# A change to a kernel

A Trainium2 kernel in Tile. Each change is traced through the code before it is run; then its result is given, and at the end why.

## The inputs

From the reference program:

~~~python
D_MODEL = 2048
BATCH = 1
SEQ = 256
DEPTH = 2
CTX_LEN = 256
GRID_W = 64
N_MOD = 6
NORM_EPS = 1e-6
NEG_INF = -1e30
ATTN_HEAD_DIM = 128
ATTN_Q_HEADS = (D_MODEL // 2) // ATTN_HEAD_DIM
ATTN_KV_HEADS = max(1, ATTN_Q_HEADS // 4)
ATTN_GROUP = ATTN_Q_HEADS // ATTN_KV_HEADS
WINDOW = 128
ATTN_BLOCK = 128
ROPE_THETA = 10000.0
GDN_HEAD_DIM = 128
GDN_HEADS = (D_MODEL // 2) // GDN_HEAD_DIM
GDN_CONV = 5
DELTA_CHUNK = 64
N_DIR = 2
FOURIER_GROUPS = 8
FOURIER_GROUP_DIM = D_MODEL // FOURIER_GROUPS
FFN_HIDDEN = -(-(8 * D_MODEL) // (3 * 256)) * 256
ATTN_W = ATTN_Q_HEADS * ATTN_HEAD_DIM
KV_W = ATTN_KV_HEADS * ATTN_HEAD_DIM
GDN_W = GDN_HEADS * GDN_HEAD_DIM
IN_SPLITS = (ATTN_W, KV_W, KV_W, 3 * GDN_W, GDN_W, N_DIR * GDN_HEADS, N_DIR * GDN_HEADS)
IN_WIDTH = sum(IN_SPLITS)
IN_OFFSETS = tuple(int(o) for o in np.cumsum(IN_SPLITS)[:-1])
MIX_WIDTH = ATTN_W + GDN_W
kernel_name = 'hybrid_swa_gdn_fourier_dit_trunk'
~~~

The reference program's inputs, by name, type and shape:

~~~text
x: float32 [1, 256, 2048]
c: float32 [1, 2048]
ctx: float32 [1, 256, 2048]
c_ctx: float32 [2048]
w_ada: float32 [2, 2048, 12288]
b_ada: float32 [2, 12288]
g_pre_mix: float32 [2, 2048]
g_post_mix: float32 [2, 2048]
g_pre_ffn: float32 [2, 2048]
g_post_ffn: float32 [2, 2048]
w_in: float32 [1, 2048, 5664]
w_conv: float32 [1, 5, 3072]
attn_sink: float32 [1, 8]
gdn_a_log: float32 [1, 2, 8]
gdn_dt_bias: float32 [1, 2, 8]
gdn_norm: float32 [1, 128]
w_out_mix: float32 [1, 2048, 2048]
w_fourier: float32 [1, 2048, 2048]
w_gate: float32 [2, 2048, 5632]
w_up: float32 [2, 2048, 5632]
w_down: float32 [2, 5632, 2048]
~~~

## The kernel

This version passes the check below. Parts that the changes do not touch are left out, as marked.

~~~python
import math
from contextlib import ExitStack
import numpy as np
import concourse.bass as bass
import concourse.tile as tile
from concourse import mybir
from concourse._compat import with_exitstack
F32 = mybir.dt.float32
F32R = mybir.dt.float32r
BF16 = mybir.dt.bfloat16
AF = mybir.ActivationFunctionType
ALU = mybir.AluOpType
AX = mybir.AxisListType
P = 128
D = 2048
KC = D // P
SEQ = 256
HID = 5632
NJ = HID // 512
JA = 6
EPS = 1e-6
HD = 128
NEG = -1.0e30
SQ = HD ** -0.5
AHEAD = 1
YS = 1.2
XT = {}
HP0 = 0
NTU = 4
KL = 1
NKO = 6
NKG = 6
NKF = 2
NKD = 1
DY = 2
FAHEAD = 6
YF = 18
ORATE = 4.0
F0RATE = 3.9
FRATE = 0
F1RATE = 10.0
LD1 = 3
LD2 = 4
LD3 = 3
LD4 = 6
YSUB = 3
MAN = False
MAN2 = True
GATE = 0
YEV = 1.3
YSQ = 2.5
YH1 = 2
YH2 = 3
PSPLIT = 0.25
NACT = 2
MSHARE = 1.0
MRATE = 4.3
WHO = 'ddddddddgpgdgpgdgggdgdpggdpggpddgdgdgpddgpddgpddgpdpggpdggpdgpdd'
PRE = (1, 1, 2, 3)
XE = 3
RING0 = '4Ara'
RING = 'roa'
SK_EV = 2
SK_M = 1
SK_P = 2
@with_exitstack
def trunk(ctx: ExitStack, tc: tile.TileContext, a: dict, dbg=None, stop=None):
    nc = tc.nc
    if dbg is None:
        dbg = lambda name, ap: None
    sb = ctx.enter_context(tc.tile_pool(name="sb", bufs=1))
    ps = ctx.enter_context(tc.tile_pool(name="ps", bufs=1, space=bass.MemoryType.PSUM))
    dr = ctx.enter_context(tc.tile_pool(name="dr", bufs=2, space=bass.MemoryType.DRAM))
    uid = [0]
    def T(shape, tag, bufs, dt=F32):
        uid[0] += 1
        return sb.tile(list(shape), dt, tag=tag, bufs=bufs, name=f"{tag}_{uid[0]}")
    def C(shape, name, dt=F32):
        return sb.tile(list(shape), dt, tag=name, bufs=1, name=name)
    def big(shape, dt=F32):
        return T(shape, "S16", 4, dt)
    def t4(shape, dt=F32):
        return T(shape, "T4", 2, dt)
    def kch(shape, dt=F32):
        return T(shape, "KCH", 2, dt)
    def ktok(shape, dt=F32):
        return T(shape, "KTOK", 1, dt)
    def vtok(shape, dt=F32):
        return T(shape, "VTOK", 1, dt)
    def zt(shape, dt=F32):
        return T(shape, "ZT", 4, dt)
    def at(shape, dt=F32):
        return T(shape, "A", 2, dt)
    def qch(shape, dt=F32):
        return T(shape, "QCH", 2, dt)
    def e2(shape, dt=F32):
        return T(shape, "E2", 3, dt)
    def c2(shape, dt=F32):
        return T(shape, "C2", 3, dt)
    def acc():
        uid[0] += 1
        return ps.tile([P, 512], F32, tag="acc", bufs=4, name=f"acc_{uid[0]}")
    def sm():
        uid[0] += 1
        return ps.tile([P, 512], F32, tag="sm", bufs=4, name=f"sm_{uid[0]}")
    clock = [0.0]
    def mm(out, l, r, start, stop):
        clock[0] += max(64, int(np.prod(r.shape[1:]))) * (4 if r.dtype == F32 else 1) / 2400.0
        nc.tensor.matmul(out, l, r, start=start, stop=stop)
    def col(n):
        return T([P, 8], "col", 10)[:, 0:n]
    V = nc.vector
    S = nc.scalar
    def split(hi, lo, src):
        S.activation(hi, src, AF.Copy)
        V.tensor_sub(lo, src, hi.bitcast(F32))
    pace = [0.0, 0.0]
    latest = []
    nload = [0]
    def every(us):
        pace[:] = [us, clock[0] + us]
    held = []
    def in_order(on):
        if held:
            held.pop().__exit__(None, None, None)
        if on:
            held.append(tc.manual_schedule(engines={mybir.EngineType.DVE}))
            held[0].__enter__()
    pool_share = [0, 0]
    ahead = []
    seq = []
    def load_w(src, n=1024):
        if not seq and not ahead:
            return load_w1(src, n)
        while seq and len(ahead) < 1 + AHEAD:
            nxt = seq.pop(0)
            ahead.append(load_w1(*nxt) if isinstance(nxt, tuple) else load_w1(nxt))
        return ahead.pop(0)
    def split_strip(srcs, tags, last):
        n = len(tags) // 2
        return [(s_, 1024, tags[2 * i:2 * i + 2]) if i < n else s_ for i, s_ in enumerate(srcs)] + \
            list(srcs[n:len(srcs) - last])
    def load_w1(src, n=1024, keep=()):
        nload[0] += 1
        raw = T([P, 1024], "araw", 2) if pace[1] and not pace[0] and nload[0] % 5 > 2 else T([P, 1024], "raw", 3)
        nc.sync.dma_start(raw[:, :n], src)
        out = []
        for c in range(0, n, 512):
            w = min(512, n - c)
            if keep:
                both = keep[c // 512]([P, 2, 512], F32R)
                hi, lo = both[:, 0], both[:, 1]
            else:
                hi = T([P, 512], "whi", 4, F32R)
                lo = T([P, 512], "wlo", 4, F32R)
            S.activation(hi[:, :w], raw[:, c:c + w], AF.Copy)
            pool_share[1] += pool_share[0]
            eng = V
            if pool_share[1] >= 1.0:
                pool_share[1] -= 1.0
                eng = nc.gpsimd
            eng.tensor_sub(lo[:, :w], raw[:, c:c + w], hi[:, :w].bitcast(F32))
            out.append((hi, lo))
            latest[:] = [lo]
        return out
    ident = C([P, P], "ident")
    nc.sync.dma_start(ident, a["k_ident"])
    c2c = C([P, KC, 2], "c2c")
    nc.sync.dma_start(c2c, a["c_cols"])
    xt = big([P, 2, D])
    ct = big([P, 2, D])
    identb = C([P, P], "identb", BF16)
    V.tensor_copy(identb, ident)
    ones = C([P, P], "ones")
    nc.gpsimd.memset(ones, 1.0)
    epsc = C([P, 1], "epsc")
    nc.gpsimd.memset(epsc, EPS)
    tri = T([P, 2, P], "K1", 3)
    nc.gpsimd.dma_start(tri, a["k_tri"])
    maskd = []
    for d in range(2):
        m = C([P, P], f"mask{d}", BF16)
        V.tensor_scalar(m, tri[:, d, :], -1.0, -NEG, ALU.add, ALU.mult)
        maskd.append(m)
    selr = C([36, 4, P], "selr", F32R)
    sel32 = T([P, 512], "E2", 3)[0:36].rearrange("p (q f) -> p q f", q=4)
    nc.gpsimd.dma_start(sel32, a["k_sel"])
    V.tensor_copy(selr, sel32)
    rowhl = C([36, 512], "rowhl", F32R)
    V.tensor_scalar_mul(rowhl, sel32.rearrange("p q f -> p (q f)"), 0.0)
    mc = C([P, 2, 6, KC], "mc")
    bada = C([P, 2, 6, KC], "bada")
    nc.gpsimd.dma_start(bada, a["b_ada"])
    gains = C([P, 4, 2, KC], "gains")
    nc.gpsimd.dma_start(gains, a["gains"])
    wconv = C([P, 24, 5], "wconv")
    nc.gpsimd.dma_start(wconv, a["w_conv"])
    off16 = C([P, 32], "off16")
    nc.gpsimd.dma_start(off16, a["k_off16"])
    dy = dr.tile([2, 2, 8, 4, 32, 32], F32, tag="dy", name="dy", bufs=1)
    zero = T([P, 512], "C2", 3)
    nc.gpsimd.memset(zero, 0.0)
    for i in range(2):
        nc.gpsimd.dma_start(dy[i].rearrange("d e b r c -> (d e b) (r c)").rearrange("a (b c) -> (a b) c", b=2), zero)
    smallr = C([P, 3, 16], "smallr")
    nc.gpsimd.dma_start(smallr, a["smallr"].partition_broadcast(P))
    gnorm = C([P, 1], "gnorm")
    nc.gpsimd.dma_start(gnorm, a["gnorm"])
    def bcast_cols(dst, cols):
        n = len(cols)
        for q in range(0, n, 4):
            p = sm()
            m = min(4, n - q)
            for i in range(m):
                mm(p[:, i * P:(i + 1) * P], cols[q + i].to_broadcast([P, P]), ident, True, True)
            S.activation(dst(q, m), p[:, 0:m * P], AF.Copy)
    S.activation(c2c, c2c, AF.Silu)
    cb = C([P, 2, 1024], "cb")
    ccb = [ktok([P, 1024]), vtok([P, 1024])]
    bcast_cols(lambda q, m: cb.rearrange("p h f -> p (h f)")[:, q * P:(q + m) * P],
               [c2c[:, k, 0:1] for k in range(KC)])
    bcast_cols(lambda q, m: ccb[q // 8][:, (q % 8) * P:(q % 8 + m) * P],
               [c2c[:, k, 1:2] for k in range(KC)])
    def ada_dot(w, rows, dst, junk):
        V.scalar_tensor_tensor(out=junk, in0=w, scalar=1.0, in1=rows, op0=ALU.mult,
                               op1=ALU.mult, accum_out=dst)
    def ada_units():
        n = 0
        for l in range(2):
            for m in range(2 if l == 0 else 0, 6):
                ac = T([P, KC, 2], "adaacc", 2)
                for k in range(KC):
                    for h in range(2):
                        raw = T([P, 1024], "araw", 2)
                        if GATE and pace[0]:
                            nc.gpsimd.tensor_copy(raw[:, 0:1], latest[0][:, 0:1].bitcast(F32))
                        nc.sync.dma_start(raw, a["ada_d"][n, h])
                        ada_dot(raw, cb[:, h], ac[:, k, h:h + 1], raw)
                        if k == KC - 1 and h == 1:
                            V.tensor_reduce(out=mc[:, l, m], in_=ac, op=ALU.add, axis=AX.X)
                            V.tensor_tensor(out=mc[:, l, m], in0=mc[:, l, m], in1=bada[:, l, m], op=ALU.add)
                        yield
                    n += 1
    ada_it = ada_units()
    ada_n = [0]
    def bg(n):
        for _ in range(n):
            if ada_n[0] < 320:
                next(ada_it)
                ada_n[0] += 1
    def ada_until(mods):
        bg(max(0, 32 * mods - ada_n[0]))
    def rstd(ssq, n, dim, eng=V):
        r = col(n)
        v = col(n)
        eng.tensor_scalar(v, ssq, 1.0 / dim, EPS, ALU.mult, ALU.add)
        S.activation(r, v, AF.Sqrt)
        V.reciprocal(r, r)
        q = col(n)
        eng.tensor_tensor(out=q, in0=r, in1=r, op=ALU.mult)
        eng.tensor_tensor(out=q, in0=q, in1=v, op=ALU.mult)
        eng.tensor_scalar(q, q, -0.5, 1.5, ALU.mult, ALU.add)
        eng.tensor_tensor(out=r, in0=r, in1=q, op=ALU.mult)
        return r
    def rstd_m2(part, last, dim):
        b, r, v, q = (col(1) for _ in range(4))
        V.tensor_scalar(b, part, 1.0 / dim, EPS, ALU.mult, ALU.add)
        S.activation(r, last, AF.Sqrt, scale=1.0 / dim, bias=b)
        V.tensor_scalar(v, last, 1.0 / dim, b, ALU.mult, ALU.add)
        V.reciprocal(r, r)
        V.scalar_tensor_tensor(out=q, in0=r, scalar=v, in1=r, op0=ALU.mult, op1=ALU.mult)
        V.scalar_tensor_tensor(out=r, in0=q, scalar=-3.0, in1=r, op0=ALU.add, op1=ALU.mult)
        return r
    aacc = T([P, KC, 2, 2, 4], "K1", 3)
    nc.gpsimd.memset(aacc, 0.0)
    zz = C([P, 2, 4, 16], "gz")
    zf = zz.rearrange("p a b c -> p (a b c)")
    mk = zf[:, 0:64].rearrange("p (k m s) -> p k m s", k=KC, m=2)
    sc1 = zf[:, 64:96].rearrange("p (k s) -> p k s", k=KC)
    junk = e2([P, 1024], BF16)
    nraw = [0]
    def ada_half(i):
        k, m, h = i // 4, i // 2 % 2, i % 2
        tag, n = {"a": ("araw", 2), "o": ("OG", 2), "z": ("ZT", 4), "r": ("raw", 3), "k": ("KCH", 2), "4": ("T4", 2), "A": ("A", 2)}[RING0[nraw[0]] if nraw[0] < len(RING0) else RING[nraw[0] % len(RING)]]
        nraw[0] += 1
        raw = T([P, 1024], tag, n)
        nc.sync.dma_start(raw, a["ada_s"][i])
        if WHO[i] == "p":
            p = sm()
            for kk in range(8):
                mm(p[:, 0:2], raw[:, kk * P:(kk + 1) * P], c2c[:, h * 8 + kk, :], kk == 0, kk == 7)
            S.activation(aacc[:, k, m, :, 2 * h], p[:, 0:2], AF.Copy)
            return
        ada_dot(raw, cb[:, h], aacc[:, k, m, 0, 2 * h:2 * h + 1], junk)
        if WHO[i] == "d":
            ada_dot(raw, ccb[h], aacc[:, k, m, 1, 2 * h:2 * h + 1], junk)
            return
        for q in range(2):
            pr = c2([P, 512])
            ql = slice(q * 512, (q + 1) * 512)
            nc.gpsimd.tensor_tensor(out=pr, in0=raw[:, ql], in1=ccb[h][:, ql], op=ALU.mult)
            S.activation(pr, pr, AF.Copy, accum_out=aacc[:, k, m, 1, 2 * h + q:2 * h + q + 1])
    xnT = [f([P, 2, 512]) for f in (t4, t4, at, at, kch, kch, zt, zt)]
    ssq = col(4)
    nst = 0
    dg = c2([P, 2, 2, P])
    def turned(i, src, k2s):
        for k2 in k2s:
            p = sm()
            for kk in range(2):
                for t in range(2):
                    k = 2 * k2 + kk
                    mm(p[:, (2 * kk + t) * P:(2 * kk + t + 1) * P], src[:, t, k * P:(k + 1) * P], dg[:, i, t], True, True)
            dst = xnT[k2][:, :, i * 256:(i + 1) * 256]
            if k2 % XE:
                S.activation(dst, p.rearrange("p (k f) -> p k f", k=2), AF.Copy)
            else:
                V.tensor_copy(dst, p.rearrange("p (k f) -> p k f", k=2))
    for i, (src, name) in enumerate(((ct, "ctx"), (xt, "x"))):
        for t in range(2):
            for _ in range(PRE[2 * i + t]):
                ada_half(nst)
                nst += 1
            nc.sync.dma_start(src[:, t], a[name][t])
            S.activation(zt([P, D], BF16), src[:, t], AF.Square, accum_out=ssq[:, 2 * i + t:2 * i + t + 1])
        r0 = rstd(ssq[:, 2 * i:2 * i + 2], 2, D, (V, nc.gpsimd)[HP0])
        for t in range(2):
            (V, nc.gpsimd)[HP0].tensor_scalar_mul(dg[:, i, t], ident, r0[:, t:t + 1])
        if i == 0:
            turned(0, ct, range(NTU))
    turned(0, ct, range(NTU, KC // 2))
    turned(1, xt, range(KC // 2))
    hT = [[big([P, KC, SEQ], F32R) for _ in range(2)] for _ in range(2)]
    def mm3(out, w, wsl, s, k, first, last, off):
        wh, wl = w
        o = out[:, off:off + 256]
        mm(o, wh[:, wsl], hT[s][0][:, k, :], first, False)
        mm(o, wl[:, wsl], hT[s][0][:, k, :], False, False)
        mm(o, wh[:, wsl], hT[s][1][:, k, :], False, last)
    def mm3w(out, w, wsl, k, first, last):
        mm3(out, w, wsl, 1, k, first, False, 0)
        mm3(out, w, wsl, 0, k, False, last, 256)
    p0 = [acc() for _ in range(4)]
    p0q = sm()
    pab = sm()
    p1 = sm()
    def mod_k(k):
        V.tensor_reduce(out=mk[:, k], in_=aacc[:, k], op=ALU.add, axis=AX.X)
        V.tensor_tensor(out=mk[:, k], in0=mk[:, k], in1=bada[:, 0, 0:2, k:k + 1].to_broadcast([P, 2, 2]), op=ALU.add)
        V.tensor_scalar(sc1[:, k], mk[:, k, 1], 1.0, gains[:, 0, 0, k:k + 1], ALU.add, ALU.mult)
        md = e2([P, 2, 256])
        for s in range(2):
            S.activation(md[:, s], xnT[k // 2][:, k % 2, (1 - s) * 256:(2 - s) * 256], AF.Identity,
                         scale=sc1[:, k, s:s + 1], bias=mk[:, k, 0, s:s + 1])
            S.activation(hT[s][0][:, k], md[:, s], AF.Copy)
            nc.gpsimd.tensor_sub(hT[s][1][:, k], md[:, s], hT[s][0][:, k].bitcast(F32))
    wk = {}
    def proj_k(k):
        w = wk.pop(k)
        for b in range(4):
            mm3w(p0[b], w[0], slice(b * P, (b + 1) * P), k, k == 0, k == KC - 1)
        mm3(p0q, w[1], slice(0, P), 0, k, k == 0, False, 0)
        mm3(p0q, w[1], slice(P, 2 * P), 0, k, False, k == KC - 1, 256)
        mm3w(pab[0:32], w[1], slice(2 * P, 2 * P + 32), k, k == 0, k == KC - 1)
        mm3w(p1, w[1], slice(2 * P + 32, 3 * P + 32), k, k == 0, k == KC - 1)
    for k in range(KC + SK_P):
        while nst < min(64, 4 * k + 4):
            ada_half(nst)
            nst += 1
        if 0 <= k - SK_M < KC:
            mod_k(k - SK_M)
        if 0 <= k - SK_P < KC:
            proj_k(k - SK_P)
        if 0 <= k - SK_P + 1 < KC:
            wk[k - SK_P + 1] = load_w(a["w_g0"][k - SK_P + 1], 928)
    def exp_fine(x, shape):
        n = int(np.prod(shape[1:]))
        names = "a b c"[:2 * len(shape) - 3]
        pat = "p (" + names + ") -> p " + names
        dims = {c: v for c, v in zip("abc", shape[1:])}
        v = lambda t: t[:, 0:n].rearrange(pat, **dims) if len(shape) > 2 else t[:, 0:n]
        y, l = v(T([P, 256], "K1", 3)), v(T([P, 256], "K1", 3))
        S.activation(y, x, AF.Exp)
        V.tensor_scalar_max(l, y, 1e-30)
        S.activation(l, l, AF.Ln)
        V.tensor_tensor(out=l, in0=x, in1=l, op=ALU.subtract)
        V.tensor_scalar(l, l, -1e-3, 1e-3, ALU.max, ALU.min)
        V.scalar_tensor_tensor(out=y, in0=l, scalar=1.0, in1=y, op0=ALU.add, op1=ALU.mult)
        return y
    abT = e2([32, 512])
    S.activation(abT, pab[0:32], AF.Copy)
    pabt = sm()
    for c in range(4):
        nc.tensor.transpose(pabt[:, c * 32:(c + 1) * 32], abT[:, c * P:(c + 1) * P], ident[0:32, 0:32])
    pv = pabt[:, 0:128].rearrange("p (c k) -> p c k", c=4)
    V.tensor_tensor(out=zz[:, 0], in0=pv[:, :, 0:16],
                    in1=smallr[:, 0:1, :].to_broadcast([P, 4, 16]), op=ALU.add)
    V.tensor_scalar_mul(zz[:, 1], pv[:, :, 16:32], -1.0)
    za = T([P, 256], "K1", 3)[:, 0:128].rearrange("p (a b c) -> p a b c", a=2, b=4)
    V.tensor_scalar_mul(za, zz, -1.0)
    V.tensor_tensor(out=za, in0=za, in1=zz, op=ALU.min)
    za = exp_fine(za, [P, 2, 4, 16])
    S.activation(za, za, AF.Ln, bias=1.0)
    V.scalar_tensor_tensor(out=zz, in0=zz, scalar=0.0, in1=za, op0=ALU.max, op1=ALU.add)
    ea = exp_fine(smallr[:, 1, :], [P, 16])
    gg = C([P, 4, 8, 2], "gg")
    V.scalar_tensor_tensor(out=gg.rearrange("p c h d -> p c (h d)"), in0=zz[:, 0], scalar=-1.0,
                           in1=ea.unsqueeze(1).to_broadcast([P, 4, 16]), op0=ALU.mult, op1=ALU.mult)
    gc = C([P, 4, 8, 2], "gc")
    gl = C([P, 4, 8, 2], "gl")
    lbmg = C([P, 4, 8, 2], "lbmg")
    egc = C([P, 4, 8, 2], "egc")
    egl = C([P, 4, 8, 2], "egl")
    tri = T([P, 2, P], "K1", 3)
    nc.gpsimd.dma_start(tri, a["k_tri"])
    pgc = sm()
    for d in range(2):
        gd = T([P, 32], "gd", 2)
        V.tensor_copy(gd.rearrange("p (c h) -> p c h", c=4), gg[:, :, :, d])
        mm(pgc[:, d * 32:(d + 1) * 32], tri[:, d, :], gd, True, True)
        mm(pgc[:, 64 + d * 32:96 + d * 32], ones, gd, True, True)
        V.tensor_copy(gc[:, :, :, d], pgc[:, d * 32:(d + 1) * 32].rearrange("p (c h) -> p c h", c=4))
        V.tensor_copy(gl[:, :, :, d], pgc[:, 64 + d * 32:96 + d * 32].rearrange("p (c h) -> p c h", c=4))
    V.scalar_tensor_tensor(out=lbmg.rearrange("p c h d -> p c (h d)"), in0=zz[:, 1], scalar=-1.0,
                           in1=gc.rearrange("p c h d -> p c (h d)"), op0=ALU.mult, op1=ALU.subtract)
    S.activation(egc, gc, AF.Exp)
    S.activation(egl, gl, AF.Exp)
    def conv_silu(p, blk, dst, n):
        ca = c2([P, n, 256])
        pv = p[:, 0:n * 256].rearrange("p (s t) -> p s t", s=n)
        S.activation(ca, pv, AF.Copy, scale=wconv[:, blk, 2:3])
        for j in (0, 1, 3, 4):
            o = j - 2
            lo, hi = max(0, -o), min(256, 256 - o)
            V.scalar_tensor_tensor(out=ca[:, :, lo:hi], in0=pv[:, :, lo + o:hi + o],
                                   scalar=wconv[:, blk, j:j + 1], in1=ca[:, :, lo:hi],
                                   op0=ALU.mult, op1=ALU.add)
        S.activation(dst, ca.rearrange("p s t -> p (s t)"), AF.Silu)
    ogdn = [None, None]
    heads = {}
    lens = C([P, 4, 2, 6], "lens")
    fins_left = {g: 6 for g in range(4)}
    dK = dr.tile([4, P, 2, 512], F32, tag="dK", name="dK", bufs=1)
    dKt = dr.tile([4, P, 2, 512], F32, tag="dKt", name="dKt", bufs=1)
    dVt = dr.tile([4, P, 2, 512], F32, tag="dVt", name="dVt", bufs=1)
    dQ = dr.tile([4, P, 2, 256], F32, tag="dQ", name="dQ", bufs=1)
    def turn(src, dst):
        p = sm()
        for c in range(4):
            nc.tensor.transpose(p[:, c * P:(c + 1) * P], src[:, c * P:(c + 1) * P], ident)
        S.activation(dst, p, AF.Copy)
        return dst
    def fin_k(g, hh, p, H=None):
        kc = e2([P, 512]) if H is None else H["K"][:, hh]
        conv_silu(p, 8 + 2 * g + hh, kc, 2)
        if H is None:
            S.dma_start(dK[g][:, hh], kc)
        yield YF
        kt = turn(kc, e2([P, 512]) if H is None else H["Kt"][:, hh].rearrange("p c f -> p (c f)"))
        if H is None:
            S.dma_start(dKt[g][:, hh], kt)
        sq = c2([P, 4, HD])
        kv_ = kt.rearrange("p (c f) -> p c f", c=4)
        V.tensor_tensor(out=sq, in0=kv_, in1=kv_, op=ALU.mult)
        V.tensor_reduce(out=lens[:, g, hh, 0:4], in_=sq, op=ALU.add, axis=AX.X)
        fins_left[g] -= 1
    def fin_v(g, hh, p, H=None):
        vc = e2([P, 512]) if H is None else H["V"][:, hh]
        conv_silu(p, 16 + 2 * g + hh, vc, 2)
        yield YF
        if H is None:
            S.dma_start(dVt[g][:, hh], turn(vc, e2([P, 512])))
        else:
            turn(vc, H["Vt"][:, hh].rearrange("p c f -> p (c f)"))
        fins_left[g] -= 1
    def fin_q(g, hh, p, H=None):
        qc = c2([P, 256]) if H is None else H["Q"][:, hh]
        conv_silu(p, 2 * g + hh, qc, 1)
        if H is None:
            S.dma_start(dQ[g][:, hh], qc)
        yield YF
        sq = T([P, 256], "K1", 3)
        V.tensor_tensor(out=sq, in0=qc, in1=qc, op=ALU.mult)
        yield 3
        pq = sm()
        for c in range(2):
            mm(pq[:, c:c + 1], sq[:, c * P:(c + 1) * P], ones[:, 0:1], True, True)
        V.tensor_copy(lens[:, g, hh, 4:6], pq[:, 0:2])
        fins_left[g] -= 1
    todo = []
    done = set()
    def add(gen, name=None):
        todo.append([gen, clock[0], name, 0])
    def step():
        while pace[0] and pace[1] <= clock[0]:
            pace[1] += pace[0]
            bg(1)
        for t in list(todo):
            if t[1] <= clock[0]:
                d = next(t[0], None)
                t[3] += 1
                if d is not None:
                    d += XT.get((t[2], t[3]), 0)
                if d is None:
                    todo.remove(t)
                    done.add(t[2])
                else:
                    t[1] = clock[0] + d * YS
    def drain(name=None):
        if name is not None and name in done:
            return
        while todo and (name is None or name not in done):
            clock[0] = max(clock[0], min(t[1] for t in todo))
            step()
    def gdn_proj(g):
        for fin, base, n in ((fin_k, 8, 2), (fin_v, 16, 2), (fin_q, 0, 1)):
            for hh in range(2):
                if (base + hh, g) == (8, 1):
                    continue
                p = acc()
                for hf in range(2):
                    w = load_w(a["w_gdn"][base + 2 * g + hh, hf])
                    for kk in range(8):
                        k = hf * 8 + kk
                        sl = slice(kk % 4 * P, (kk % 4 + 1) * P)
                        if n == 2:
                            mm3w(p, w[kk // 4], sl, k, k == 0, k == KC - 1)
                        else:
                            mm3(p, w[kk // 4], sl, 0, k, k == 0, k == KC - 1, 0)
                        step()
                add(fin(g, hh, p))
        add(gdn_a(g), f"a{g}")
        add(gdn_b(g), f"b{g}")
    def bl(i, n=32):
        return slice(n * i, n * i + n)
    def gdn_a(g):
        while fins_left[g] or (g > 0 and f"a{g - 1}" not in done) or (g > 1 and f"b{g - 2}" not in done):
            yield 1
        if g == 0:
            K, Q = H["K"], H["Q"]
        else:
            K, Q = kch([P, 2, 512]), qch([P, 2, 256])
# ... lines 543 to 547 left out
        def sc_(*shape):
            n = int(np.prod(shape))
            v = gs[:, off[0]:off[0] + n]
            off[0] += n
            if len(shape) == 2:
                return v.rearrange("p (c h) -> p c h", c=shape[0])
            return v.rearrange("p (c h d) -> p c h d", c=shape[0], h=shape[1])
# ... lines 555 to 570 left out
        V.tensor_tensor(out=so2, in0=nk, in1=rq, op=ALU.mult)
# ... lines 572 to 575 left out
        V.tensor_tensor(out=dvs, in0=B, in1=gl[:, :, hs, :], op=ALU.add)
        S.activation(dvs, dvs, AF.Exp)
        prow = sm()
        for c in range(4):
            nc.tensor.transpose(prow[0:4, c * P:(c + 1) * P], R[:, c].rearrange("p h d -> p (h d)"), ident)
        split(rowhl[0:4], rowhl[32:36], prow[0:4, :])
        yield 3
        Z = [zt([P, 4, 2, P]) for _ in range(2)]
        Zv = [Z[d].rearrange("p c h f -> p (c h) f") for d in range(2)]
        A = at([P, 2, 2, 2, P])
        for hh in range(2):
# ... lines 587 to 594 left out
            for d in range(2):
# ... lines 596 to 600 left out
                E = e2([P, 4, P])
# ... lines 602 to 613 left out
        dz = dr.tile([2, 8, 4, 32, 32], F32, tag="dz", name=f"dz{g}")
        S.dma_start(dz.rearrange("d e b r c -> (b r) (d e) c"), Zc.rearrange("p d e c -> p (d e) c"))
        YZ = t4([P, 4, 16, 16])
# ... lines 617 to 624 left out
        V.tensor_tensor(out=Zc.rearrange("p d e c -> p (d e) c"), in0=Zc.rearrange("p d e c -> p (d e) c"),
                        in1=off16.unsqueeze(1).to_broadcast([P, 16, 32]), op=ALU.mult)
        yield LD2
        Y = Y2[:, 0]
# ... lines 629 to 643 left out
    def gdn_b(g):
        while f"a{g}" not in done or (g > 0 and f"b{g - 1}" not in done):
            yield 1
        H = heads[g]
# ... lines 648 to 650 left out
        YD = t4([P, 2, 2, 8, 32])
# ... lines 652 to 682 left out
        Y64 = T([P, 8, 64], "Y64", 1)
# ... lines 684 to 797 left out
    def proj(warr, npair, lhs, tiles, kept=None, nkeep=0, last=0):
# ... lines 799 to 817 left out
    def lhs_x(k, t):
        return tuple(hT[0][i][:, k, t * P:(t + 1) * P] for i in range(2))
    def lhs_kv(k, t):
        s, u = (1, t) if t < 2 else (0, t - 2)
        return tuple(hT[s][i][:, k, u * P:(u + 1) * P] for i in range(2))
    rope = C([P, 2, 3, 64], "rope")
    nc.gpsimd.dma_start(rope, a["k_rope"])
    def do_rope(dst, src, nh, t):
        sv = src.rearrange("p (h f) -> p h f", f=64)
        dv_ = dst.rearrange("p (h f) -> p h f", f=64)
        tmp = e2([P, nh * 2, 64])
        V.tensor_tensor(out=dv_, in0=sv, in1=rope[:, t, 0:1, :].to_broadcast([P, nh * 2, 64]), op=ALU.mult)
        V.tensor_tensor(out=tmp[:, 0::2], in0=sv[:, 1::2], in1=rope[:, t, 1:2, :].to_broadcast([P, nh, 64]), op=ALU.mult)
        V.tensor_tensor(out=tmp[:, 1::2], in0=sv[:, 0::2], in1=rope[:, t, 2:3, :].to_broadcast([P, nh, 64]), op=ALU.mult)
        V.tensor_tensor(out=dv_, in0=dv_, in1=tmp, op=ALU.add)
    dq = dr.tile([2, P, 4, 256], F32, tag="dq", name="dq", bufs=1)
    dk = dr.tile([P, 2, 4, P], F32, tag="dk", name="dk", bufs=1)
    dvv = dr.tile([P, 4, 256], F32, tag="dv", name="dvv", bufs=1)
    dzs = dr.tile([2, 2, P, 512], F32, tag="dzs", name="dzs", bufs=1)
    def fin_kv(pkv):
        for c in range(4):
# ... lines 839 to 847 left out
            for h in range(2):
                nc.tensor.transpose(p[:, h * P:(h + 1) * P], kr[:, h * P:(h + 1) * P], ident)
            ks = T([P, 2, P], "K1", 3)
            V.tensor_copy(ks.rearrange("p h f -> p (h f)"), p[:, 0:256])
            nc.gpsimd.dma_start(dk[:, :, c], ks)
    def fin_qr(kv, pq_):
        for t in range(2):
            qr = c2([P, 512])
            do_rope(qr, pq_[t], 4, t)
            yield 4
            p = sm()
            for h in range(4):
                nc.tensor.transpose(p[:, h * P:(h + 1) * P], qr[:, h * P:(h + 1) * P], ident)
            qs = c2([P, 4, P])
            S.activation(qs.rearrange("p h f -> p (h f)"), p, AF.Copy)
            nc.gpsimd.dma_start(dq[kv][:, :, t * P:(t + 1) * P], qs)
    def fin_z(hf, pz):
        for t in range(2):
            zs = c2([P, 512])
            S.activation(zs, pz[t], AF.Silu)
            nc.gpsimd.dma_start(dzs[hf, t], zs)
        yield 1
    att = {}
    def attend(kv):
        for hp in range(2):
# ... lines 873 to 881 left out
            for i in range(2):
                h = kv * 4 + hp * 2 + i
                for t in range(2):
# ... lines 885 to 900 left out
                    for c in range(4):
                        nc.tensor.transpose(p[:, c * P:(c + 1) * P], pr[:, c * P:(c + 1) * P], ident)
                    PT = e2([P, 4, P])
                    S.activation(PT.rearrange("p c f -> p (c f)"), p, AF.Copy)
# ... lines 905 to 910 left out
    H = dict(K=kch([P, 2, 512]), Kt=ktok([P, 2, 4, HD]), Vt=vtok([P, 2, 4, HD]), Q=qch([P, 2, 256]), V=zt([P, 2, 512]))
# ... lines 912 to 932 left out
    def attend_later(kv):
        while not {"b2", "kv", f"q{kv}"} <= done:
            yield 1
        if not att:
            att["kT"] = zt([P, 2, 512])
            nc.gpsimd.dma_start(att["kT"], dk.rearrange("p h c f -> p h (c f)"))
            att["V"] = zt([P, 4, 256])
            nc.gpsimd.dma_start(att["V"], dvv)
        yield from attend(kv)
# ... lines 942 to 947 left out
    for hf in range(2):
        zs = zt([P, 2, 4, HD])
        sz = col(8)
        for t in range(2):
# ... lines 952 to 955 left out
            V.tensor_reduce(out=sz[:, t * 4:t * 4 + 4], in_=sq, op=ALU.add, axis=AX.X)
        rz = rstd(sz, 8, HD)
        for t in range(2):
            for h in range(4):
                V.scalar_tensor_tensor(out=zs[:, t, h], in0=ogdn[t][:, hf * 4 + h], scalar=rz[:, t * 4 + h:t * 4 + h + 1],
                                       in1=zs[:, t, h], op0=ALU.mult, op1=ALU.mult)
        for hp in range(2):
            p = sm()
            for i in range(2):
                for t in range(2):
                    nc.tensor.transpose(p[:, i * 256 + t * P:i * 256 + t * P + P], zs[:, t, hp * 2 + i], ident)
            h = 8 + hf * 4 + hp * 2
            hi = mrg[0][:, h:h + 2].rearrange("p h f -> p (h f)")
# ... lines 969 to 976 left out
    def make_row(gate, gain):
        gcol = T([P, KC], "gcol", 1)
        V.scalar_tensor_tensor(out=gcol, in0=gate, scalar=-0.5, in1=gain, op0=ALU.mult, op1=ALU.mult)
        rows = [T([P, 1024], "OG", 2) for _ in range(2)]
        bcast_cols(lambda q, m: rows[q // 8][:, (q % 8) * P:(q % 8 + m) * P], [gcol[:, k:k + 1] for k in range(KC)])
        return rows
    def evac_y(t, p, y, ssy, n, add_, rows):
        dst = y[:, t, n * 512:(n + 1) * 512]
        if ssy is None:
            S.activation(dst, p, AF.Copy)
            return
        src = p
        if add_:
            V.tensor_tensor(out=dst, in0=p, in1=dst, op=ALU.add)
            src = dst
        S.activation(T([P, 512], "K1", 3, BF16), src, AF.Square, accum_out=ssy[:, t, n:n + 1])
        V.tensor_tensor(out=dst, in0=src, in1=rows[n // 2][:, (n % 2) * 512:(n % 2) * 512 + 512], op=ALU.mult)
    def fin_y(pt, *args):
        yield YEV
        for t, p in pt.items():
            evac_y(t, p, *args)
            yield 0.7
    def out_proj(warr, npair, lhs, y, rows, add_, x, mods, nkeep, emit=None):
        ssy = T([P, 2, 4], "ssy", 2)
        dg = T([P, 4, P], "St", 1)
        def tail(t, p):
            s1 = col(1)
# ... lines 1004 to 1021 left out
            r = rstd_m2(s1, sq[:, 2:3], D)
            V.tensor_scalar(dg[:, t], ident, r, -0.5, ALU.mult, ALU.mult)
            yield 0.5
        for n in range(3):
# ... lines 1026 to 1036 left out
        for n in range(3):
            done.discard(f"y{n}")
        return dg
    def pre_norm(x, dg, l, m, gain):
        sc = T([P, KC], "psc", 1)
        V.scalar_tensor_tensor(out=sc, in0=mc[:, l, m + 1], scalar=1.0, in1=gain, op0=ALU.add, op1=ALU.mult)
        hi, lo = big([P, KC, SEQ], F32R), big([P, KC, SEQ], F32R)
        def piece(t):
# ... lines 1045 to 1047 left out
            for k4 in range(KC // 4):
                p = sm()
                for i in range(4):
                    k = k4 * 4 + i
                    mm(p[:, i * P:(i + 1) * P], x[:, t, k * P:(k + 1) * P], dg[:, t], True, True)
                md = e2([P, 4, P])
                for i in range(4):
                    k = k4 * 4 + i
                    scale, shift, src = sc[:, k:k + 1], mc[:, l, m, k:k + 1], p[:, i * P:(i + 1) * P]
                    if i < NACT:
                        S.activation(md[:, i], src, AF.Identity, scale=scale, bias=shift)
                    else:
                        V.tensor_scalar(md[:, i], src, scale, shift, ALU.mult, ALU.add)
                ks = slice(k4 * 4, k4 * 4 + 4)
                S.activation(hi[:, ks, ts_], md, AF.Copy)
# ... lines 1063 to 1065 left out
        def hsl(k, t):
            while made[t][1] < min(KC, (k // 4 + 2) * 4):
                next(made[t][0])
                made[t][1] += 4
            return hi[:, k, t * P:(t + 1) * P], lo[:, k, t * P:(t + 1) * P]
        return hsl
    def ffn(l, x, dg, y, rows_of, us, emit=None):
        hsl = pre_norm(x, dg, l, 3, gains[:, 2, l])
        def fin_hid(sg, pu, hh, hl):
            yield YH1
# ... lines 1076 to 1079 left out
            for t in range(2):
                p = sm()
                for i in range(4):
                    nc.tensor.transpose(p[:, i * P:(i + 1) * P], hv[t][:, i * P:(i + 1) * P], ident)
                pv = p.rearrange("p (i f) -> p i f", i=4)
                S.activation(hh[:, :, t * P:(t + 1) * P], pv, AF.Copy)
# ... lines 1086 to 1107 left out
            def lhs_h(k, t):
                drain(f"hid{js[k // 4]}")
                return tuple(hid[k // 4][i][:, k % 4, t * P:(t + 1) * P] for i in range(2))
# ... lines 1111 to 1128 left out
    def plan_out(warr, npair, nkeep, first):
        seq.extend(warr(n)[q] for n in range(3) for q in range(npair))
        seq.extend(split_strip([warr(3)[q] for q in range(npair)], free[first:first + 2 * nkeep], KL))
    plan_out(lambda n: a["w_out"][n], 8, NKO, 0)
    for l in range(2):
# ... lines 1134 to 1141 left out
        plan_out(lambda n: a["w_dn"][l, n, 2 * JA:], 2 * (NJ - JA), NKD, 10)
    dg = out_proj(lambda n: a["w_out"][n], 8, lhs_m, yb, rows, False, xr, 3, NKO)
    dbg("x1", xr)
    if stop == "x1":
        return
    dft = []
    def load_dft():
        while f"hid{NJ - 2}" not in done:
            yield 1
        raws = [qch([P, 516]), qch([P, 512]), T([P, 512], "Zc", 1)]
        for i, src in enumerate((a["k_dft_d"], a["k_dft_l"][:, 0], a["k_dft_l"][:, 1])):
            nc.sync.dma_start(raws[i], src.rearrange("p k n -> p (k n)"))
        while f"hid{NJ - 1}" not in done:
            yield 1
# ... lines 1156 to 1164 left out
    def rows_0():
        ada_until(4)
        return make_row(mc[:, 0, 5], gains[:, 3, 0])
    add(load_dft(), "dft")
    dg = ffn(0, xr, dg, yb, rows_0, F0RATE)
    dbg("x2", xr)
    if stop == "x2":
        return
    hsl = pre_norm(xr, dg, 1, 0, gains[:, 0, 1])
    drain("dft")
    DD, CL, SL, NS = ([t.rearrange("p (k n) -> p k n", k=2) for t in dft[2 * i:2 * i + 2]] for i in range(4))
# ... lines 1176 to 1178 left out
    def over_d(g, t):
# ... lines 1180 to 1189 left out
        for kc in range(2):
            src = hsl(2 * g + kc, t)
            for x_, y_ in three:
                mm(p[:, 0:258], src[x_], DD[y_][:, kc, :], i == 0, i == 5)
                i += 1
        split(*dst, p[:, 0:258])
# ... lines 1196 to 1225 left out
    lhs_f = lambda k, t: tuple(yt[k // 4][i][:, k % 4, t * P:(t + 1) * P] for i in range(2))
    dg = out_proj(lambda n: a["w_four"][n], 8, lhs_f, yb, rows, False, xr, 9, NKF)
    dbg("x3", xr)
    if stop == "x3":
        return
    def rows_1():
        ada_until(10)
        return make_row(mc[:, 1, 5], gains[:, 3, 1])
    ffn(1, xr, dg, yb, rows_1, F1RATE, emit=lambda t, sl: nc.sync.dma_start(a["out"][t][:, sl], xr[:, t, sl]))
    drain()
def consts():
# ... lines 1237 to 1251 left out
    cols = np.tile(np.arange(64), SEQ // 64)
# ... lines 1253 to 1259 left out
    C_, S_ = np.cos(ph), np.sin(ph)
# ... lines 1261 to 1269 left out
def prep(inp):
# ... lines 1271 to 1282 left out
    sl = []
    for i, f in enumerate(WHO):
        blk = wa[0, i % 2 * 1024:(i % 2 + 1) * 1024, i // 2 % 2, i // 4]
        sl.append(blk.reshape(8, P, P).transpose(1, 0, 2).reshape(P, 1024) if f == "p" else blk.T)
# ... lines 1287 to 1306 left out
    def nk(wm, nn):
        kk = wm.shape[0] // 256
        return c(wm.reshape(kk, 2, P, nn, 512).transpose(3, 0, 2, 1, 4).reshape(nn, kk, P, 1024))
# ... lines 1310 to 1316 left out
_INS = ['x', 'c', 'ctx', 'c_ctx', 'w_ada', 'b_ada', 'g_pre_mix', 'g_post_mix', 'g_pre_ffn', 'g_post_ffn',
        'w_in', 'w_conv', 'attn_sink', 'gdn_a_log', 'gdn_dt_bias', 'gdn_norm', 'w_out_mix', 'w_fourier',
        'w_gate', 'w_up', 'w_down']
def kernel(**inputs):
# ... lines 1321 to 1325 left out
    for n, v in arrays.items():
        a[n] = nc.dram_tensor(f"in_{n}", v.shape, mybir.dt.from_np(v.dtype), kind="ExternalInput").ap()
    a["out"] = nc.dram_tensor("out", (2, P, D), F32, kind="ExternalOutput").ap()
# ... lines 1329 to 1333 left out
~~~

## The check

Each version is built for the chip and then run in the instruction-level simulator with its race detector on. The run must end, and the outputs must be finite and agree with the reference within bounds. A version can fail by a data race, a semaphore race, a deadlock, NaN or inf, wrong values, a read of memory that it has not written, or a refusal by the build. The simulator fills memory that was never written with NaN and refuses most reads of bytes that still belong to an earlier tile. Tile gives a tile its slot at its first write; tiles of one tag take their slots in the order in which the code first writes them, while other ready work may be reordered; a deadlock over slots is found when the kernel is built.

## Change 1, to the kernel above

~~~diff
--- before.py
+++ after.py
@@ -25,8 +25,6 @@
 AHEAD = 1
 YS = 1.2
 XT = {}
-HP0 = 0
-NTU = 4
 KL = 1
 NKO = 6
 NKG = 6
@@ -55,11 +53,11 @@
 NACT = 2
 MSHARE = 1.0
 MRATE = 4.3
-WHO = 'ddddddddgpgdgpgdgggdgdpggdpggpddgdgdgpddgpddgpddgpdpggpdggpdgpdd'
-PRE = (1, 1, 2, 3)
+WHO = 'ddddddddgpgdgpgdgggdgdpggdpggpdddpgdgpddgpddgpddgpdpggpdggpdgpdd'
+PRE = (1, 2, 2, 3)
 XE = 3
-RING0 = '4Ara'
-RING = 'roa'
+RING0 = 'oAakzrraoz'
+RING = 'rozza'
 SK_EV = 2
 SK_M = 1
 SK_P = 2
@@ -250,17 +248,17 @@
                 ada_n[0] += 1
     def ada_until(mods):
         bg(max(0, 32 * mods - ada_n[0]))
-    def rstd(ssq, n, dim, eng=V):
+    def rstd(ssq, n, dim):
         r = col(n)
         v = col(n)
-        eng.tensor_scalar(v, ssq, 1.0 / dim, EPS, ALU.mult, ALU.add)
+        V.tensor_scalar(v, ssq, 1.0 / dim, EPS, ALU.mult, ALU.add)
         S.activation(r, v, AF.Sqrt)
         V.reciprocal(r, r)
         q = col(n)
-        eng.tensor_tensor(out=q, in0=r, in1=r, op=ALU.mult)
-        eng.tensor_tensor(out=q, in0=q, in1=v, op=ALU.mult)
-        eng.tensor_scalar(q, q, -0.5, 1.5, ALU.mult, ALU.add)
-        eng.tensor_tensor(out=r, in0=r, in1=q, op=ALU.mult)
+        V.tensor_tensor(out=q, in0=r, in1=r, op=ALU.mult)
+        V.tensor_tensor(out=q, in0=q, in1=v, op=ALU.mult)
+        V.tensor_scalar(q, q, -0.5, 1.5, ALU.mult, ALU.add)
+        V.tensor_tensor(out=r, in0=r, in1=q, op=ALU.mult)
         return r
     def rstd_m2(part, last, dim):
         b, r, v, q = (col(1) for _ in range(4))
@@ -304,8 +302,8 @@
     ssq = col(4)
     nst = 0
     dg = c2([P, 2, 2, P])
-    def turned(i, src, k2s):
-        for k2 in k2s:
+    def turned(i, src):
+        for k2 in range(KC // 2):
             p = sm()
             for kk in range(2):
                 for t in range(2):
@@ -323,13 +321,10 @@
                 nst += 1
             nc.sync.dma_start(src[:, t], a[name][t])
             S.activation(zt([P, D], BF16), src[:, t], AF.Square, accum_out=ssq[:, 2 * i + t:2 * i + t + 1])
-        r0 = rstd(ssq[:, 2 * i:2 * i + 2], 2, D, (V, nc.gpsimd)[HP0])
+        r0 = rstd(ssq[:, 2 * i:2 * i + 2], 2, D)
         for t in range(2):
-            (V, nc.gpsimd)[HP0].tensor_scalar_mul(dg[:, i, t], ident, r0[:, t:t + 1])
-        if i == 0:
-            turned(0, ct, range(NTU))
-    turned(0, ct, range(NTU, KC // 2))
-    turned(1, xt, range(KC // 2))
+            V.tensor_scalar_mul(dg[:, i, t], ident, r0[:, t:t + 1])
+        turned(i, src)
     hT = [[big([P, KC, SEQ], F32R) for _ in range(2)] for _ in range(2)]
     def mm3(out, w, wsl, s, k, first, last, off):
         wh, wl = w
~~~

### Trace

1. The diff, hunk by hunk.
 - Constants: `HP0` and `NTU` go.
 - `WHO`: index 32 goes from 'g' to 'd' and index 33 from 'd' to 'p'; the length stays 64.
 - `PRE` goes from (1, 1, 2, 3) to (1, 2, 2, 3).
 - `RING0` goes from '4Ara' to 'oAakzrraoz', and `RING` from 'roa' to 'rozza'. These choose the pool tag of each `raw` tile in `ada_half`: OG 2 slots, A 2, araw 2, KCH 2, ZT 4, raw 3.
 - `rstd`: the `eng` argument goes, and V is used throughout.
 - `turned` loses `k2s` and always runs `range(KC // 2)`, that is k2 = 0..7.
 - The ctx/x loop: `turned(i, src)` stands inside `for i`, replacing `turned(0, ct, range(NTU))` in the loop and the two calls after it. Touched: tags T4, A, KCH and ZT through `xnT`, and PSUM tag sm.

2. Names and engines. Is any removed name still read? The printed uses of `HP0` and `NTU` are all in changed lines. The remaining caller, `rstd(sz, 8, HD)`, passes no engine. With `HP0 = 0` the tuple already chose V, so the `rstd` and `dg` lines issue the same instructions as before. That hunk is neutral.

3. `WHO`. Half 32 is k=8, m=0, h=0, now 'd': two `ada_dot` calls write `aacc[:, 8, 0, 0, 0]` and `aacc[:, 8, 0, 1, 0]`. Half 33 is k=8, m=0, h=1, now 'p': eight matmuls into `p[:, 0:2]` and a copy to `aacc[:, 8, 0, :, 2]`. The host packing follows the string through `for i, f in enumerate(WHO)`, with `if f == "p"` choosing the layout, so data and arithmetic agree. Unwritten `aacc` columns hold 0 from the memset. Values hold here.

4. Which tag does each early half take, and at what point in the code? `nraw` runs with `nst`.
 - i=0, t=0: `PRE[0]` = 1, half 0 takes 'o' (OG).
 - i=0, t=1: `PRE[1]` = 2, half 1 takes 'A' and half 2 takes 'a' (araw).
 - Then `turned(0, ct)`, all eight k2.
 - i=1, t=0: `PRE[2]` = 2, half 3 takes 'k' (KCH) and half 4 takes 'z' (ZT).
 - i=1, t=1: `PRE[3]` = 3, halves 5, 6, 7 take 'r', 'r', 'a'.
 - Then `turned(1, xt)`, and the main k loop starts from half 8.

5. Tag A. Half 1 occupies one of two A slots before `turned(0, ct)` first writes `xnT[2]` and `xnT[3]`. Does `xnT[3]` get a slot? Half 1 is read only by its two `ada_dot` calls, on `cb[:, h]` and `ccb[h]`, both filled earlier by `bcast_cols`. Nothing there depends on `xnT`, so the slot comes free.

6. Tag ZT. First writes in code order: two junk tiles of `AF.Square` for ct, then `xnT[6]` and `xnT[7]`, then half 4, then two more junk tiles. The junk tiles have no later reader, so two of the four slots circulate while `xnT[6]` and `xnT[7]` stay. Later 'z' halves use those two slots and are released by their dots or products. Taken alone, this tag keeps moving.

7. Tag KCH, with `T(shape, "KCH", 2, dt)`: two slots. `xnT = [f([P, 2, 512]) for f in (t4, t4, at, at, kch, kch, zt, zt)]` makes `xnT[4]` and `xnT[5]` both KCH. A slot is given at the first write, not at that line. The first write is the evacuation in `turned(0, ct)` at k2=4 and k2=5, into `xnT[k2][:, :, 0:256]`. Both slots are then taken. Half 3, coming next in the code, is a third KCH tile: `raw = T([P, 1024], tag, n)` first written by `nc.sync.dma_start(raw, a["ada_s"][i])`.

8. When does a KCH slot come free? `xnT[4]` is read by `mod_k(8)` and `mod_k(9)`, and `xnT[5]` by `mod_k(10)` and `mod_k(11)`, through `S.activation(md[:, s], xnT[k // 2]...)`. So half 3's DMA must follow at least `mod_k(9)`.

9. Can `mod_k(9)` run without half 3? It reads `aacc[:, 9]`, written by halves 36 to 39, so no bytes tie it directly. The tie is in the tags. Each `mod_k` makes `md = e2([P, 2, 256])`, tag E2, and tiles of one tag are first written in code order. The md of k=8 or 9 therefore comes after the md of k=0. That one is written by an activation with `scale=sc1[:, 0, ...]` and `bias=mk[:, 0, ...]`, and `mk[:, 0]` is the reduction `V.tensor_reduce(out=mk[:, k], in_=aacc[:, k], ...)` over all of `aacc[:, 0]`.

10. Does `aacc[:, 0]` need half 3? With i=3, k = 0, m = 3 // 2 % 2 = 1, h = 1. `WHO[3]` is 'd', so two dots read raw 3 and write `aacc[:, 0, 1, 0, 2]` and `aacc[:, 0, 1, 1, 2]`. The reduction at k=0 waits for them.

11. The circle: raw 3 needs a KCH slot; the slot needs the last read of `xnT[4]` (in `mod_k(9)`) or of `xnT[5]` (in `mod_k(11)`); those need their md tiles; these follow md of k=0 in E2; that needs raw 3. Could reordering open it by giving raw 3 a slot before `xnT[4]`? Its DMA has no data dependence and would be ready early, but tiles of KCH keep the code's order of first writes. Could `xnT[4]` be released sooner? It also awaits its x half from `turned(1, xt)`, but its last reads are those of `mod_k(8)` and `mod_k(9)`, and its slot is not free before them, so nothing shortens its life.

12. Correction to a possible objection: the earlier text also put all of `turned(0, ...)` before the main k loop. There, however, `RING0` '4A' fell on halves 0 and 1, ahead of the first `turned` call, and 'r', 'o', 'a' never named a tag held by `xnT`. Thus no half came after `xnT` in KCH. The new 'k' at index 3 does.

13. Remaining places. `RING` 'rozza' from half 10 on uses raw, OG, ZT and araw, none of them fully held by `xnT`. The sm evacuations in `turned` keep their matmul, then copy, order. No new operand puts GpSimd on PSUM: its product reads `raw` and `ccb`, both SBUF.

14. Weighing. The arithmetic and the packing agree with the reference. The KCH circle holds on every schedule that keeps the first-write order of each tag, and it is met while slots are being assigned, before any value is computed. The forecast is a deadlock over slots, found when the kernel is built: half 3 waits for a KCH slot held by `xnT[4]` and `xnT[5]`, whose readers wait on half 3.

Verdict before the run: it deadlocks (chance of passing: 5 in 100).

### Result

The version deadlocked.

~~~text
DeadlockException: Deadlock detected!
Tile Y64_698_4784 (needed by I-4785, InstMemset from kernel.py::679) is waiting for a slot of tag 'Y64' of pool 'sb' (bufs=1); all of that tag's slots are held by Y64_513_3334.
Tile T4_415_2477 (needed by I-2478, InstMemset from kernel.py::614) is waiting for a slot of tag 'T4' of pool 'sb' (bufs=2); all of that tag's slots are held by T4_18_161, T4_19_162.
Tile KCH_44_249 (needed by I-250, InstDMACopy from kernel.py::285) is waiting for a slot of tag 'KCH' of pool 'sb' (bufs=2); all of that tag's slots are held by KCH_22_165, KCH_23_166.
Tile raw_89_452 (needed by I-453, InstDMACopy from kernel.py::144) is waiting for a slot of tag 'raw' of pool 'sb' (bufs=3); all of that tag's slots are held by raw_47_260, raw_48_264, raw_84_387.
Tile OG_109_558 (needed by I-559, InstDMACopy from kernel.py::285) is waiting for a slot of tag 'OG' of pool 'sb' (bufs=2); all of that tag's slots are held by OG_79_366, OG_87_396.
Tile araw_118_585 (needed by I-586, InstDMACopy from kernel.py::285) is waiting for a slot of tag 'araw' of pool 'sb' (bufs=2); all of that tag's slots are held by araw_49_268, araw_99_483.
Tile ZT_97_471 (needed by I-472, InstDMACopy from kernel.py::285) is waiting for a slot of tag 'ZT' of pool 'sb' (bufs=4); all of that tag's slots are held by ZT_24_167, ZT_25_168, ZT_45_253, ZT_94_462.
If the tiles on a line above must be live at the same time, raise bufs= for their tag or give some of them another tag.
  line 1324, in kernel: with tile.TileContext(nc) as tc:
~~~

## Trying a fix

Step 11 found this circle. KCH_44_249, written at line 285, is half 3's `raw`, from the 'k' of `RING0`; KCH_22_165 and KCH_23_166 are `xnT[4]` and `xnT[5]`, filling bufs=2. A repair must put the KCH half before `turned(0, ct)`; swapping indices 2 and 3 does so.

~~~diff
--- before.py
+++ after.py
@@ -57,5 +57,5 @@
 PRE = (1, 2, 2, 3)
 XE = 3
-RING0 = 'oAakzrraoz'
+RING0 = 'oAkazrraoz'
 RING = 'rozza'
 SK_EV = 2
~~~

Half 2 now takes KCH before `xnT[4]` and `xnT[5]`, and its two dots free the slot without needing `xnT`. Half 3 takes araw, which only ada halves use in this phase. Later halves name raw, OG, ZT and araw; ZT keeps two slots beside `xnT[6]` and `xnT[7]`. Tile sizes and slot counts stay the same. The remaining risk is a second slot fault hidden behind this one, in the main loop or in left-out lines. Chance of passing: 90 in 100.

The patched version passed the check.

The patched version passed the check and was not run on a chip. The run confirms that the circle over KCH is gone and that no second fault was behind it. The patch cures the fault, adds no ordering aid and keeps every other line of the change. Half 2 now holds a KCH slot that `xnT[5]` may have to wait for. The word "must" in the try is too strict: the rule asks only that a KCH slot can come free without work that waits on the half, so giving half 3 a tag that `xnT` does not fill would also break this circle. The printed lines show no other place to mend.

## Why change 1 failed

The rule that decides is the check's own: tiles of one tag are first written in the order of the code, so a slot held by earlier tiles must come free without work that waits on the new tile. Before the change, `RING0` '4Ara' and `RING` 'roa' named no 'k', and their '4' and 'A' fell on halves 0 and 1, ahead of the first `turned` call.

On a chip. The build stops while the instructions are being ordered, so no program exists and nothing reaches a chip.

The trace in hindsight. Steps 7 to 11 decided it. The KCH line of the message confirms the third tile and its two holders. The way back through E2 and `aacc[:, 0]` is not in the message and follows from the code.

Step 9 is false where it says "so no bytes tie it directly": halves 36, 38 and 39 ('g', 'd', 'd') write the same `junk` tile as half 3's dots, so `aacc[:, 9]` also depends on half 3 by write after write. This adds a second path and leaves the finding intact.

The patched version bears out step 5 for another tag: a half that stands before `turned(0, ct)` gives its slot back by its own dots, now in KCH as in A. The deciding steps rest on printed lines.

To carry over. When a change gives a new use to a tag already held by long-lived tiles, or moves those tiles' first write, list the tag's first writes in code order. Check that each waiting tile's slot can be freed without work that depends on that tile.
